# A change to a kernel

A Trainium2 kernel in Tile. Each change is traced through the code before it is run; then its result is given, and at the end why.

## The inputs

From the reference program:

~~~python
D_MODEL = 2048
BATCH = 1
SEQ = 512
DEPTH = 1
CHUNK = 64
MIX_WIDTH = D_MODEL
POOL_WIDTH = MIX_WIDTH // 2
POOL_WINDOWS = (2, 4, 8, 16)
POOL_GROUP = POOL_WIDTH // len(POOL_WINDOWS)
HGRN_WIDTH = MIX_WIDTH - POOL_WIDTH
HGRN_HEAD_DIM = 128
HGRN_HEADS = HGRN_WIDTH // HGRN_HEAD_DIM
IN_WIDTH = POOL_WIDTH + 4 * HGRN_WIDTH
D_FF = 4 * D_MODEL
EPS = 1e-6
kernel_name = "hybrid_pool_hgrn2_sandwich_block"
_drawn_inputs = setup_inputs
def setup_inputs(seed: int = 0) -> dict:
    key = jax.random.key(seed)
    ks = jax.random.split(key, 16)
    f32 = jnp.float32
    nrm = lambda k, s, sc: jax.random.normal(k, s, f32) * sc
    gain = lambda k, s: 1.0 + 0.05 * jax.random.normal(k, s, f32)
    return {
        "x": jax.random.normal(ks[0], (BATCH, SEQ, D_MODEL), f32),
        "w_in": nrm(ks[1], (DEPTH, D_MODEL, IN_WIDTH), D_MODEL ** -0.5),
        "pool_w": nrm(ks[2], (DEPTH, len(POOL_WINDOWS), POOL_GROUP, POOL_GROUP), POOL_GROUP ** -0.5),
        "pool_b": nrm(ks[3], (DEPTH, len(POOL_WINDOWS), POOL_GROUP), 0.02),
        "pool_scale": gain(ks[4], (DEPTH, POOL_WIDTH)),
        "lb_logits": nrm(ks[5], (DEPTH + 1, HGRN_WIDTH), 0.5),
        "hgrn_norm_w": gain(ks[6], (DEPTH, HGRN_WIDTH)),
        "w_out": nrm(ks[7], (DEPTH, MIX_WIDTH, D_MODEL), MIX_WIDTH ** -0.5),
        "norm_mix_pre": gain(ks[8], (DEPTH, D_MODEL)),
        "norm_mix_post": gain(ks[9], (DEPTH, D_MODEL)),
        "norm_mlp_pre": gain(ks[10], (DEPTH, D_MODEL)),
        "norm_mlp_post": gain(ks[11], (DEPTH, D_MODEL)),
        "w_mlp_in": nrm(ks[12], (DEPTH, D_MODEL, D_FF), D_MODEL ** -0.5),
        "w_mlp_out": nrm(ks[13], (DEPTH, D_FF, D_MODEL), D_FF ** -0.5),
    }
def setup_inputs(seed=0):
    import zlib
    import numpy as np
    out = dict(_drawn_inputs(seed))
    spreads = {}
    factors = {'pool_b': 5.34}
    for name, (base, spread) in spreads.items():
        noise = np.random.default_rng([zlib.crc32(name.encode()), seed]).standard_normal(out[name].shape)
        drawn = base * np.exp(spread * noise) if base else spread * noise
        out[name] = __import__('jax').numpy.asarray(drawn.astype(out[name].dtype))
    for name, factor in factors.items():
        out[name] = (out[name] * factor).astype(out[name].dtype)
    return out
~~~

## The kernel

This version passes the check below. Parts that the changes do not touch are left out, as marked.

~~~python
from contextlib import ExitStack
import concourse.bass as bass
import concourse.tile as tile
from concourse import mybir
from concourse.masks import make_identity
from concourse._compat import with_exitstack
F32 = mybir.dt.float32
F32R = mybir.dt.float32r
U32 = mybir.dt.uint32
AF = mybir.ActivationFunctionType
ALU = mybir.AluOpType
AX = mybir.AxisListType
PSUM = bass.MemoryType.PSUM
P = 128
T = 512
NT = T // P
D = 2048
DFF = 8192
HW = 1024
EPS = 1e-6
PAD = 16
LEVELS = (1, 2, 4, 8, 16, 32, 64)
# ... lines 23 to 41 left out
):
# ... lines 43 to 50 left out
    const = ctx.enter_context(tc.tile_pool(name="const", bufs=1))
    small = ctx.enter_context(tc.tile_pool(name="small", bufs=2))
    pairs = ctx.enter_context(tc.tile_pool(name="pairs", bufs=6))
    wraw = ctx.enter_context(tc.tile_pool(name="wraw", bufs=2))
    wspl = ctx.enter_context(tc.tile_pool(name="wspl", bufs=2))
    dram = ctx.enter_context(tc.tile_pool(name="dram", bufs=1, space=bass.MemoryType.DRAM))
    psg_pool = tc.tile_pool(name="psg", bufs=4, space=PSUM)
    psg = psg_pool.__enter__()
    pss_pool = tc.tile_pool(name="pss", bufs=4, space=PSUM)
    pss = pss_pool.__enter__()
    x2_dram = dram.tile([T, D], F32, name="x2_dram")
    h1_dram = dram.tile([DFF // 512, 2, P, 4, 256], F32, name="h1_dram")
    ident = const.tile([P, P], F32, name="ident")
    make_identity(nc, ident)
    ones = const.tile([P, P], F32, name="ones")
    nc.gpsimd.memset(ones, 1.0)
    ones_r = const.tile([P, P], F32R, name="ones_r")
    nc.vector.tensor_copy(ones_r, ones)
    masks = {}
    for m in LEVELS[:-2]:
        nb = 64 // m
        mk = const.tile([P, nb, m], F32, name=f"mask{m}")
# ... lines 73 to 79 left out
    for w in (2, 4, 8, 16):
        e = const.tile([P, w], F32, name=f"edge{w}")
# ... lines 82 to 84 left out
    NV = 56
    vrows = const.tile([NV, P], F32, name="vrows")
    prow = const.tile([16, P], F32, name="prow")
    nc.sync.dma_start(prow, norm_mix_pre[0].rearrange("(r c) -> r c", c=P))
    eps_t = const.tile([P, 1], F32, name="eps_t")
    nc.vector.memset(eps_t, EPS)
    warm = const.tile([P, 1], F32, name="warm")
# ... lines 92 to 102 left out
    vec = const.tile([P, NV], F32, name="vec")
    def vcol(nm, i):
        return vec[:, voff[nm] + i:voff[nm] + i + 1]
    def vcols(nm, n):
        return vec[:, voff[nm]:voff[nm] + n]
    def rsqrt_tiny(dst, m_ap, n):
        s = small.tile([P, n], F32, name="rs_s")
        nc.scalar.activation(out=s, in_=m_ap, func=AF.Sqrt)
        nc.vector.reciprocal(out=dst, in_=s)
        t = small.tile([P, n], F32, name="rs_t")
        nc.vector.tensor_tensor(out=t, in0=dst, in1=dst, op=ALU.mult)
        nc.vector.tensor_tensor(out=t, in0=t, in1=m_ap, op=ALU.mult)
        nc.vector.tensor_scalar(out=t, in0=t, scalar1=-0.5, scalar2=1.5, op0=ALU.mult, op1=ALU.add)
        nc.vector.tensor_tensor(out=dst, in0=dst, in1=t, op=ALU.mult)
    def mean_eps(dst, ss, n):
        nc.vector.tensor_scalar(out=dst, in0=ss, scalar1=1.0 / n, scalar2=EPS, op0=ALU.mult, op1=ALU.add)
    def row_bcast(dst, col):
        dg = small.tile([P, NT, P], F32, tag="junk", name="rb_dg")
        nc.vector.tensor_tensor(out=dg, in0=ident.unsqueeze(1).to_broadcast([P, NT, P]),
                                in1=col.unsqueeze(2).to_broadcast([P, NT, P]), op=ALU.mult)
        yield 2
        ps = pss.tile([P, T], F32, tag="s", name="rb_ps")
        nc.tensor.matmul(ps, ones, dg.rearrange("p a b -> p (a b)"), start=True, stop=True)
        nc.scalar.copy(out=dst, in_=ps)
    class Clock:
        def __init__(self):
            self.tasks = []
        def add(self, gen, wait=0):
            self.tasks.append([wait, gen])
        def tick(self):
            for tk in list(self.tasks):
                if tk[0] > 0:
                    tk[0] -= 1
                if tk[0] == 0:
                    try:
                        tk[0] = next(tk[1])
                    except StopIteration:
                        self.tasks.remove(tk)
        def drain(self):
            while self.tasks:
                self.tick()
    clock = Clock()
    wlist = []
    wtiles = {}
    wnext = {"dma": 0, "split": 0}
    behind = {"dma": [], "split": []}
    def w_dma(pieces=1):
        g = w_dma_gen(pieces)
        if pieces > 1:
            return g
        next(g, None)
    def w_dma_gen(pieces):
# ... lines 155 to 161 left out
        raw = wraw.tile([P, 4, 512], F32, tag="raw", name=f"wr{i}")
# ... lines 163 to 168 left out
    def w_split_gen(pieces):
# ... lines 170 to 176 left out
        hi = wspl.tile([P, 4, 512], F32R, tag="hi", name=f"wh{i}")
        lo = wspl.tile([P, 4, 512], F32R, tag="lo", name=f"wl{i}")
# ... lines 179 to 187 left out
    def w_split(pieces=2):
        for _ in w_split_gen(pieces):
            pass
    def new_pair(nm):
        t = pairs.tile([P, 2, 4, 512], F32R, tag="pp", name=nm)
        return t[:, 0], t[:, 1]
    unit_no = [0]
    late = {}
    def take_unit():
        i = unit_no[0]
        unit_no[0] += 1
        while wnext["split"] <= i:
            w_split()
            w_dma()
        return wtiles.pop(i)
    def block(bank, act, w, j, w_stationary, first, last, kts=range(4)):
        (ah, al), (wh, wl) = act, w
        js = slice(j * P, (j + 1) * P)
        for kt in kts:
# ... lines 207 to 215 left out
    def new_banks(name):
        return [psg.tile([P, 512], F32, tag="g", name=f"{name}_{j}") for j in range(4)]
    def gemm_group(name, acts, w_stationary, evac, feeder=None, merge=0, during=None):
        banks = None
        n = len(acts)
        for ui in range(n - merge):
            act = acts[ui]
            if banks is None:
                banks = new_banks(name)
            if feeder and ui == 0:
# ... lines 226 to 229 left out
                for kt in range(4):
# ... lines 231 to 238 left out
                    for j in range(4):
                        block(banks[j], act, w, j, w_stationary, True, n == 1, kts=(kt,))
                    clock.tick()
                    if kt == 2:
                        next(sp, None)
# ... lines 244 to 250 left out
            for j in range(4):
                block(banks[j], act, w, j, w_stationary, ui == 0, ui == n - 1)
                if ui == n - 1:
                    evac(j, banks[j])
                if feeder and ui < n - 1:
                    feeder(ui + 1, j)
                if j < 2:
                    next(sp, None)
                    if j == 1:
                        w_dma()
                clock.tick()
        if merge:
            ws = []
# ... lines 264 to 270 left out
            for j in range(4):
                for k in range(merge):
                    ui = n - merge + k
                    block(banks[j], acts[ui], ws[k], j, w_stationary, ui == 0, ui == n - 1)
                    if ui == n - 1:
                        evac(j, banks[j])
                    clock.tick()
                    if during:
                        during(j, k)
# ... lines 280 to 288 left out
    NC = DFF // 512
    xT = [new_pair(f"xT{u}") for u in range(4)]
    ss_x = const.tile([P, NT, 4], F32, name="ss_x")
    rstd1 = const.tile([P, NT], F32, name="rstd1")
    rbc = const.tile([P, T], F32, name="rbc")
    hg = tc.tile_pool(name="hg", bufs=1)
    hgp = hg.__enter__()
    xts = []
    for u in range(4):
        xt = hgp.tile([P, NT, 512], F32, tag=("Q", "K", "V", "ST")[u], name=f"xt{u}")
# ... lines 299 to 309 left out
    def keep_warm(n):
        ps = pss.tile([P, P], F32, tag="s", name="warm_ps")
        for _ in range(n):
            nc.tensor.matmul(ps, ident, ones, start=True, stop=True)
    keep_warm(6)
    npre = const.tile([P, 16], F32, name="npre")
    pps = pss.tile([P, 512], F32, tag="s", name="pps")
    nc.tensor.transpose(out=pps[:, :16], in_=prow, identity=ident[:16, :16])
    nc.vector.tensor_copy(npre, pps[:, :16])
    def vec_task():
        vps = pss.tile([P, 512], F32, tag="s", name="vps")
        nc.tensor.transpose(out=vps[:, :NV], in_=vrows, identity=ident[:NV, :NV])
        nc.vector.tensor_copy(vec, vps[:, :NV])
        yield 1
    def feed(pair, kt, srcs, gain):
        ph, pl = pair
        ps = pss.tile([P, 512], F32, tag="s", name="fps")
        for t in range(NT):
            nc.tensor.transpose(out=ps[:, t * P:(t + 1) * P], in_=srcs[t], identity=ident)
        nc.scalar.activation(out=ph[:, kt, :], in_=ps, func=AF.Copy, scale=gain)
        nc.vector.scalar_tensor_tensor(out=pl[:, kt, :], in0=ps, scalar=gain, in1=ph[:, kt, :].bitcast(F32),
                                       op0=ALU.mult, op1=ALU.subtract)
    def feed_x(u, kt):
        feed(xT[u], kt, [xts[u][:, t, kt * P:(kt + 1) * P] for t in range(NT)], npre[:, u * 4 + kt:u * 4 + kt + 1])
    def norm1_task():
        for u in range(4):
            for t in range(NT):
                junk = small.tile([P, 512], F32, tag="junk", name="junk")
                nc.scalar.activation(out=junk, in_=xts[u][:, t, :], func=AF.Square,
                                     accum_out=ss_x[:, t, u:u + 1])
            yield 1
        ssr = small.tile([P, NT], F32, name="ssr")
        nc.vector.tensor_reduce(out=ssr, in_=ss_x, axis=AX.X, op=ALU.add)
        mean_eps(ssr, ssr, D)
        rsqrt_tiny(rstd1, ssr, NT)
        yield from row_bcast(rbc, rstd1)
    lbv = const.tile([P, 8], F32, name="lbv")
    nomlb = const.tile([P, 8], F32, name="nomlb")
    omlb = const.tile([P, 8], F32, name="omlb")
    def lower_bound_task():
        mx = small.tile([P, 8], F32, name="lb_mx")
        e0 = small.tile([P, 8], F32, name="lb_e0")
        e1 = small.tile([P, 8], F32, name="lb_e1")
# ... lines 353 to 364 left out
    def pool_chunk(c, tags):
        st = {}
        UW = PAD + T
        def evac(j, bank):
            if j == 0:
                st["U"] = hgp.tile([P, 4, UW], F32, tag=tags[0], name=f"pu{c}")
                nc.gpsimd.memset(st["U"][:, :, 0:PAD], 0.0)
                st["pw"] = hgp.tile([P, 2, 2, 256], F32, tag="ST", name=f"pw{c}")
                nc.sync.dma_start(st["pw"], pool_w[0, 2 * c:2 * c + 2].rearrange("g (ct p) o -> p g ct o", p=P))
            nc.vector.tensor_tensor(out=st["U"][:, j, PAD:], in0=bank, in1=rbc, op=ALU.mult)
        def task():
            U = st["U"]
            A = hgp.tile([P, 4, UW], F32, tag=tags[1], name=f"pa{c}")
            B = hgp.tile([P, 4, UW], F32, tag=tags[2], name=f"pb{c}")
            def add(dst, src, sh, lo, sl):
                nc.vector.tensor_tensor(out=dst[:, sl, lo:], in0=src[:, sl, lo:], in1=src[:, sl, lo - sh:UW - sh],
                                        op=ALU.add)
            def diff(g, w, s):
                sl = slice(2 * g, 2 * g + 2)
                nc.vector.tensor_tensor(out=s[:, sl, PAD:PAD + w], in0=s[:, sl, PAD:PAD + w],
                                        in1=edge[w].unsqueeze(1).to_broadcast([P, 2, w]), op=ALU.mult)
                nc.vector.scalar_tensor_tensor(out=s[:, sl, PAD:], in0=s[:, sl, PAD:], scalar=1.0 / w,
                                               in1=U[:, sl, PAD:], op0=ALU.mult, op1=ALU.subtract)
            lo2, hi2 = slice(0, 2), slice(2, 4)
            pw = hgp.tile([P, 2, 2, 2, 256], F32R, tag="K", name=f"ps{c}")
# ... lines 390 to 392 left out
            def split(g, sl, s):
                nc.scalar.copy(out=dh[:, sl], in_=s[:, sl, PAD:])
                nc.vector.tensor_tensor(out=dl[:, sl], in0=s[:, sl, PAD:], in1=dh[:, sl].bitcast(F32), op=ALU.subtract)
# ... lines 396 to 419 left out
            for g, (w, s) in enumerate(ws):
                for o in range(2):
                    ps = pss.tile([P, 512], F32, tag="s", name="pps")
# ... lines 423 to 436 left out
    class Hgrn:
        def __init__(self, c):
            self.c = c
        def evac_f(self, j, bank):
            if j == 0:
                self.F = hgp.tile([P, 4, T], F32, tag="F", name=f"F{self.c}")
            nc.vector.tensor_tensor(out=self.F[:, j, :], in0=bank, in1=rbc, op=ALU.mult)
        def gates(self):
            self.K = hgp.tile([P, 4, T], F32, tag="K", name=f"K{self.c}")
# ... lines 446 to 456 left out
        def evac_q(self, j, bank):
            if j == 0:
                self.Q = hgp.tile([P, 4, T], F32, tag="Q", name=f"Q{self.c}")
            nc.vector.tensor_tensor(out=self.Q[:, j, :], in0=bank, in1=rbc, op=ALU.mult)
            if j == 0:
                clock.add(chain(self.scores, self.states), 0)
        def evac_v(self, t, bank):
            if t == 0:
                self.V = hgp.tile([P, NT, 512], F32, tag="V", name=f"V{self.c}")
            nc.scalar.activation(out=self.V[:, t, :], in_=bank, func=AF.Copy, scale=rstd1[:, t:t + 1])
        def evac_g(self, t, bank):
            if t == 0:
                self.G = hgp.tile([P, NT, 512], F32, tag="K", name=f"G{self.c}")
            nc.scalar.activation(out=self.G[:, t, :], in_=bank, func=AF.Sigmoid, scale=rstd1[:, t:t + 1])
        def scores(self):
            F, Q, K = self.F, self.Q, self.K
            self.ST = hgp.tile([P, 4, NT, P], F32, tag="ST", name=f"ST{self.c}")
            sc = hgp.tile([P, 2, 2, 512], F32R, tag="V", name=f"sc{self.c}")
            def col_products(i, a, b):
                pr = small.tile([P, 512], F32, tag="junk", name="pr")
                nc.vector.tensor_tensor(out=pr.rearrange("p (h x) -> p h x", h=a.shape[1]), in0=a, in1=b, op=ALU.mult)
                nc.scalar.copy(out=sc[:, i, 0], in_=pr)
                nc.vector.tensor_tensor(out=sc[:, i, 1], in0=pr, in1=sc[:, i, 0].bitcast(F32), op=ALU.subtract)
            def col_sums(i):
                ps = pss.tile([P, 512], F32, tag="s", name="cps")
                nc.tensor.matmul(ps, ones_r, sc[:, i, 0], start=True, stop=False)
                nc.tensor.matmul(ps, ones_r, sc[:, i, 1], start=False, stop=True)
                return ps
            def diag(h):
                nc.vector.tensor_tensor(out=self.ST[:, h], in0=col_sums(h % 2).rearrange("p (w t) -> p w t", t=P),
                                        in1=ident.unsqueeze(1).to_broadcast([P, NT, P]), op=ALU.mult)
            def halves(x, hp, k):
                return x[:, 2 * hp:2 * hp + 2].rearrange("p h (b two) -> p h b two", two=2)[:, :, :, k]
# ... lines 490 to 503 left out
        def level(self, m, hp):
            nb = 64 // m
            hs = slice(2 * hp, 2 * hp + 2)
            Q, K = self.Q[:, hs], self.K[:, hs]
            ps = pss.tile([P, 2, NT, nb, m], F32, tag="s", name="lps")
# ... lines 509 to 518 left out
        def decay(self, m, hp):
            hs = slice(2 * hp, 2 * hp + 2)
            NB = 2 * T // (2 * m)
            Qv, Kv, Fv = (x[:, hs].rearrange("p h (b two i) -> p (h b) two i", two=2, i=m)
                          for x in (self.Q, self.K, self.F))
            nc.vector.tensor_tensor(out=Qv[:, :, 1, :], in0=Qv[:, :, 1, :],
                                    in1=Fv[:, :, 0, m - 1:m].to_broadcast([P, NB, m]), op=ALU.mult)
            nc.vector.tensor_tensor(out=Kv[:, :, 0, :], in0=Kv[:, :, 0, :],
                                    in1=Fv[:, :, 1, m - 1:m].to_broadcast([P, NB, m]), op=ALU.mult)
            nc.vector.tensor_tensor(out=Fv[:, :, 1, m - 1:m], in0=Fv[:, :, 1, m - 1:m],
                                    in1=Fv[:, :, 0, m - 1:m], op=ALU.mult)
        def merge(self, m, hp, ps):
            nb = 64 // m
            dst = self.ST[:, 2 * hp:2 * hp + 2].rearrange("p h w (b two i) -> p (h w) b two i", two=2, i=m)
            src = ps.rearrange("p (x b i) -> p x b i", b=nb, i=m)
            if m >= 32:
                for b in range(nb):
                    r = slice(2 * m * b, 2 * m * b + m)
                    nc.scalar.copy(out=dst[r, :, b, 1, :], in_=src[r, :, b, :])
            else:
                mk = masks[m].bitcast(U32).unsqueeze(1).to_broadcast([P, 8, nb, m])
                nc.vector.copy_predicated(dst[:, :, :, 1, :], mk, src)
        def states(self):
            self.S = []
            kts = {}
            for h in range(5):
                if h < 4:
                    tp = pss.tile([P, NT, P], F32, tag="s", name="ktps")
                    for w in range(3):
                        nc.tensor.transpose(out=tp[:, w, :], in_=self.K[:, h, w * P:(w + 1) * P], identity=ident)
                    kts[h] = hgp.tile([P, 3, P], F32, tag="KT", bufs=2, name="kt")
                    nc.scalar.copy(out=kts[h], in_=tp[:, 0:3, :])
                if h:
                    g = h - 1
                    kv = pss.tile([P, NT, P], F32, tag="s", name="kvps")
# ... lines 554 to 556 left out
                    S = hgp.tile([P, 3, P], F32, tag=f"S{g}", name=f"S{self.c}_{g}")
                    nc.vector.tensor_copy(S[:, 0, :], kv[:, 0, :])
                    for w in (1, 2):
                        nc.vector.scalar_tensor_tensor(out=S[:, w, :], in0=S[:, w - 1, :],
                                                       scalar=self.F[:, g, w * P + 127:w * P + 128],
                                                       in1=kv[:, w, :], op0=ALU.mult, op1=ALU.add)
                    self.S.append(S)
                yield 1
        def outputs(self):
            c = self.c
            ssh = small.tile([P, 4, NT], F32, name="ssh")
            for h in range(4):
                hs = slice(h * P, (h + 1) * P)
                po = pss.tile([P, NT, P], F32, tag="s", name="po")
                for w in range(NT):
                    nc.tensor.matmul(po[:, w, :], self.ST[:, h, w, :], self.V[:, w, hs], start=True, stop=w == 0)
                    if w:
                        nc.tensor.matmul(po[:, w, :], self.Q[:, h, w * P:(w + 1) * P], self.S[h][:, w - 1, :],
                                         start=False, stop=True)
                nc.vector.tensor_tensor(out=self.G[:, :, hs], in0=po, in1=self.G[:, :, hs], op=ALU.mult)
                sq = small.tile([P, 512], F32, tag="junk", name="junk")
                nc.scalar.activation(out=sq.rearrange("p (w e) -> p w e", e=P), in_=self.G[:, :, hs], func=AF.Square)
                nc.vector.tensor_reduce(out=ssh[:, h, :], in_=sq.rearrange("p (w e) -> p w e", e=P),
                                        axis=AX.X, op=ALU.add)
                yield 1
            rh = small.tile([P, 4, NT], F32, name="rh")
            sf = ssh.rearrange("p a b -> p (a b)")
            mean_eps(sf, sf, P)
            rsqrt_tiny(rh.rearrange("p a b -> p (a b)"), sf, 16)
            ph, pl = new_pair(f"mh{c}")
            mixp[("h", c)] = (ph, pl)
            for h in range(4):
                Gv = self.G[:, :, h * P:(h + 1) * P]
                nc.vector.tensor_tensor(out=Gv, in0=Gv, in1=rh[:, h, :].unsqueeze(2).to_broadcast([P, NT, P]),
                                        op=ALU.mult)
            yield 2
            for h in range(4):
                ps = pss.tile([P, 512], F32, tag="s", name="ops")
                for w in range(NT):
                    nc.tensor.transpose(out=ps[:, w * P:(w + 1) * P], in_=self.G[:, w, h * P:(h + 1) * P],
                                        identity=ident)
                g = vcol("hnw", 4 * c + h)
                nc.scalar.activation(out=ph[:, h, :], in_=ps, func=AF.Copy, scale=g)
                nc.vector.scalar_tensor_tensor(out=pl[:, h, :], in0=ps, scalar=g, in1=ph[:, h, :].bitcast(F32),
                                               op0=ALU.mult, op1=ALU.subtract)
                yield 1
    hgr = [Hgrn(0), Hgrn(1)]
    pe0, pt0 = pool_chunk(0, ("F", "Q", "V"))
    pe1, pt1 = pool_chunk(1, ("F", "Q", "V"))
    evacs = {U0: pe0, U1: pe1}
    for c in range(2):
        evacs[(F0, F1)[c]] = hgr[c].evac_f
        evacs[(Q0, Q1)[c]] = hgr[c].evac_q
        evacs[(V0, V1)[c]] = hgr[c].evac_v
        evacs[(G0, G1)[c]] = hgr[c].evac_g
    def chain(*gens):
        for g in gens:
            yield from g()
    clock.add(norm1_task(), 3)
    clock.add(vec_task(), 9)
    clock.add(lower_bound_task(), 14)
    for ci, c in enumerate(proj_order):
        gemm_group(f"pj{c}", xT, c not in (V0, V1, G0, G1), evacs[c],
                   feeder=feed_x if ci == 0 else None)
        if c == U0:
            clock.add(pt0(), 1)
        elif c == U1:
            clock.add(pt1(), 1)
        elif c in (F0, F1):
            clock.add(hgr[c == F1].gates(), 1)
        elif c in (G0, G1):
            clock.add(hgr[c == G1].outputs(), 1)
    class MixActs:
        order = (("h", 0), ("p", 0), ("h", 1), ("p", 1))
        def __len__(self):
            return 4
        def __getitem__(self, i):
            return mixp[self.order[i]]
    ss_m = const.tile([P, NT, 4], F32, name="ss_m")
    def late_pools():
        clock.drain()
        hg.__exit__(None, None, None)
        yp = ctx.enter_context(tc.tile_pool(name="yp", bufs=2))
        tp2 = ctx.enter_context(tc.tile_pool(name="tp2", bufs=3))
        late["tp2"], late["yp"] = tp2, yp
        ys = [yp.tile([P, 2, D], F32, tag="Y", name=f"Y{k}") for k in range(2)]
        late["Y"] = [ys[t // 2][:, t % 2, :] for t in range(NT)]
        late["wpost"] = tp2.tile([P, D], F32, tag="big", bufs=1, name="wpost")
        nc.gpsimd.dma_start(late["wpost"], norm_mix_post[0:1, :].broadcast_to([P, D]))
        nc.scalar.mul(late["wpost"], late["wpost"], -0.5)
    def row_rstd(t):
        ss = small.tile([P, 1], F32, name="sst")
        m = small.tile([P, 1], F32, name="msq")
        y = small.tile([P, 1], F32, name="rt_y")
        r = small.tile([P, 1], F32, name="rt")
        nc.vector.tensor_reduce(out=ss, in_=ss_m[:, t, :], axis=AX.X, op=ALU.add)
        nc.scalar.activation(out=y, in_=ss, func=AF.Sqrt, scale=1.0 / D, bias=eps_t)
        mean_eps(m, ss, D)
        nc.vector.reciprocal(out=y, in_=y)
        nc.vector.scalar_tensor_tensor(out=r, in0=y, scalar=m, in1=y, op0=ALU.mult, op1=ALU.mult)
        nc.vector.scalar_tensor_tensor(out=r, in0=r, scalar=3.0, in1=y, op0=ALU.subtract, op1=ALU.mult)
        return r
    ss2 = const.tile([P, NT, 4], F32, name="ss2")
    rstd2 = const.tile([P, NT], F32, name="rstd2")
    def residual_task(t):
        Y = late["Y"]
        rt = row_rstd(t)
        for u in range(4):
            us = slice(u * 512, (u + 1) * 512)
            yv = Y[t][:, us]
            nc.vector.scalar_tensor_tensor(out=yv, in0=yv, scalar=rt, in1=late["xr", t][:, us],
                                           op0=ALU.mult, op1=ALU.add)
            if t >= 2 and u == 1:
                yield 2
        nc.gpsimd.dma_start((out2d if t < 3 else x2_dram)[t * P:(t + 1) * P, :], Y[t])
        if t < 2:
            yield 3
            row_square(t)
    def row_square(t):
        for u in range(4):
            junk = small.tile([P, 512], F32, tag="junk", name="junk")
            nc.scalar.activation(out=junk, in_=late["Y"][t][:, u * 512:(u + 1) * 512], func=AF.Square,
                                 accum_out=ss2[:, t, u:u + 1])
    def norm2_task():
        for t in (2, 3):
            row_square(t)
            yield 1
        ssr = small.tile([P, NT], F32, name="ssr")
        nc.vector.tensor_reduce(out=ssr, in_=ss2, axis=AX.X, op=ALU.add)
        mean_eps(ssr, ssr, D)
        rsqrt_tiny(rstd2, ssr, NT)
        yield from row_bcast(rbc, rstd2)
        late["rbc2"] = True
    def load_xr(i):
        xr = pairs.tile([P, 2, D], F32, tag="pp", name=f"xr{i}")
        for k in range(2):
            t = 2 * i + k
            nc.gpsimd.dma_start(xr[:, k], x2d[t * P:(t + 1) * P, :])
            late["xr", t] = xr[:, k]
    def evac_mix(n):
        def f(t, bank):
            if n == 0 and t == 0:
                late_pools()
            yv = late["Y"][t][:, n * 512:(n + 1) * 512]
            junk = small.tile([P, 512], F32, tag="junk", name="junk")
            nc.scalar.activation(out=junk, in_=bank, func=AF.Square, accum_out=ss_m[:, t, n:n + 1])
            nc.vector.tensor_tensor(out=yv, in0=bank, in1=late["wpost"][:, n * 512:(n + 1) * 512], op=ALU.mult)
            if n == 3:
                clock.add(residual_task(t), 0)
        return f
    NP = DFF // 1024
    ORDER = (1, 2, 5, 3, 6, 7, 4)
    slots = [(g, i, q) for g in range(2 * NP) for i in ORDER for q in range(2)]
    X, YZ, HI, LO, A = {}, {}, {}, {}, {}
    def w_block(g, a, b, q):
        if g < NP:
            w, r0, c0 = w1, (2 * (a - 1) + q) * 512, (2 * g + b - 1) * 512
        else:
            w, r0, c0 = w2, (2 * (g - NP) + a - 1) * 512, (2 * q + b - 1) * 512
        return w[r0:r0 + 512, c0:c0 + 512].rearrange("(kt p) c -> p kt c", p=P)
    def load_x(x):
        if x < 4 * NP:
            nc.sync.dma_start(X[x % 3], w_block(x // 2, 1, 1, x % 2))
    def load_yz(n):
        if n < 8 * NP:
            g, k = divmod(n, 4)
            nc.sync.dma_start(YZ[n % 2], w_block(g, 2, 1 + k // 2, k % 2))
    def split_gen(k):
        if k >= len(slots):
            return
        g, i, q = slots[k]
        x, n = 2 * g + q, 4 * g + q + (0 if i == 2 else 2)
        raw, hi, lo = X[x % 3] if i in (1, 5, 6, 4) else YZ[n % 2], HI[k % 2], LO[k % 2]
        for h in range(2):
            ks = slice(2 * h, 2 * h + 2)
            nc.scalar.copy(out=hi[:, ks, :], in_=raw[:, ks, :])
            nc.vector.tensor_tensor(out=lo[:, ks, :], in0=raw[:, ks, :], in1=hi[:, ks, :].bitcast(F32),
                                    op=ALU.subtract)
            if h == 0:
                yield
        more = {1: (1, 2), 5: (2, 2), 6: (2, 1), 3: (1, 2)}.get(i)
        if more:
            nc.gpsimd.dma_start(raw, w_block(g, *more, q), accum_op=ALU.add)
        elif i == 4:
            load_x(x + 3)
        else:
            load_yz(n + 2)
    def w_split_all(k):
        for _ in split_gen(k):
            pass
    def begin_x(x):
        X[x] = wraw.tile([P, 4, 512], F32, tag="raw", name=f"X{x}")
        load_x(x)
    def new_act(i, pool=None, tag="pp"):
        A[i] = (pool or pairs).tile([P, 2, 8, 256], F32R, tag=tag, name=f"a{i}")
    def split_in(i, q, src, neg=False):
        a = A[i][:, :, 4 * q:4 * q + 4]
        if neg:
            nc.scalar.activation(out=a[:, 0], in_=src, func=AF.Copy, scale=-1.0)
            nc.vector.scalar_tensor_tensor(out=a[:, 1], in0=src, scalar=-1.0, in1=a[:, 0].bitcast(F32),
                                           op0=ALU.mult, op1=ALU.subtract)
        else:
            nc.scalar.copy(out=a[:, 0], in_=src)
            nc.vector.tensor_tensor(out=a[:, 1], in0=src, in1=a[:, 0].bitcast(F32), op=ALU.subtract)
    def to_sum(dst, src, op):
        nc.vector.tensor_tensor(out=dst, in0=dst, in1=src, op=op)
    RM = {}
    def raw_in(tp, kh, q):
        if (tp, kh) == (2, 2):
            if q not in RM:
                RM[q] = tp2.tile([P, 4, 256], F32, tag="tmp", bufs=3, name=f"A22{q}")
            return RM[q]
        return RM[tp, kh][:, 4 * q:4 * q + 4]
    def feed_in(tp, u, engine):
        dst = raw_in(tp, 1 + u // 2, u % 2)
        for k2 in range(2):
            ps = pss.tile([P, 2, 256], F32, tag="s", name="fps")
            for k in range(2):
                c = u * 512 + (2 * k2 + k) * P
                for t in range(2):
                    nc.tensor.transpose(out=ps[:, k, t * P:(t + 1) * P],
                                        in_=late["Y"][2 * tp - 2 + t][:, c:c + P], identity=ident)
            g0 = u * 4 + 2 * k2
            if engine == "act":
                for k in range(2):
                    nc.scalar.activation(out=dst[:, 2 * k2 + k], in_=ps[:, k], func=AF.Copy,
                                         scale=vcol("mpre", g0 + k))
            else:
                gain = vec[:, voff["mpre"] + g0:voff["mpre"] + g0 + 2].unsqueeze(2).to_broadcast([P, 2, 256])
                nc.vector.tensor_tensor(out=dst[:, 2 * k2:2 * k2 + 2], in0=ps, in1=gain, op=ALU.mult)
    def during_mix(j, k):
        if (j, k) == (2, 1):
            for x in range(2):
                if x not in X:
                    begin_x(x)
            yx = pairs.tile([P, 2, 2048], F32, tag="pp", name="YX")
            X[2], YZ[1] = (yx[:, h].rearrange("p (a b) -> p a b", a=4) for h in range(2))
            ru = pairs.tile([P, 2, 8, 256], F32, tag="pp", name="RU")
            RM[1, 1] = yx[:, 0].rearrange("p (a b) -> p a b", a=8)
            RM[2, 1], RM[1, 2] = ru[:, 0], ru[:, 1]
            load_yz(1)
            new_act(1)
            feed_in(1, 0, "act")
            split_in(1, 0, raw_in(1, 1, 0))
        elif (j, k) == (3, 0):
            HI[0] = wspl.tile([P, 4, 512], F32R, tag="hi", name="mh0")
            LO[0] = wspl.tile([P, 4, 512], F32R, tag="lo", name="ml0")
            w_split_all(0)
    behind["dma"] = [lambda: begin_x(0), lambda: begin_x(1)]
    for n in range(4):
        if n == 2:
            load_xr(0)
            load_xr(1)
        last = n == 3
        gemm_group(f"om{n}", MixActs(), False, evac_mix(n), merge=2 if last else 0,
                   during=during_mix if last else None)
    tp2, yp = late["tp2"], late["yp"]
    YZ[0] = tp2.tile([P, 4, 512], F32, tag="big", bufs=1, name="YZ0")
    load_yz(0)
    HI[1] = wspl.tile([P, 4, 512], F32R, tag="hi", name="mh1")
    LO[1] = wspl.tile([P, 4, 512], F32R, tag="lo", name="ml1")
    ps_in = [psg.tile([P, 512], F32, tag="g", name=f"mi{k}") for k in range(4)]
    PA, PG = ps_in[0:2], ps_in[2:4]
    def spl(i, q, tp, kh, neg=False):
        return lambda: split_in(i, q, raw_in(tp, kh, q), neg)
    def acc(dst, src, op, q):
        return lambda: to_sum(raw_in(*dst, q), raw_in(*src, q), op)
    def s7(q):
        return acc((1, 1), (2, 1), ALU.subtract, q)
    def s1(q):
        return acc((2, 1), (2, 2), ALU.subtract, q)
    def s2(q):
        return acc((2, 2), (1, 1), ALU.add, q)
    def s3(q):
        return acc((1, 2), (2, 2), ALU.subtract, q)
    def feed_step(tp, u, engine):
        return lambda: feed_in(tp, u, engine)
    plan = {
        0: ([feed_step(1, 1, "act"), spl(1, 1, 1, 1)], [feed_step(1, 2, "dve")]),
        1: ([lambda: new_act(2), spl(2, 0, 1, 2)], [feed_step(1, 3, "act")]),
        2: ([spl(2, 1, 1, 2), feed_step(2, 0, "dve")], [feed_step(2, 2, "act"), s7(0)]),
        3: ([lambda: new_act(5), s1(0), spl(5, 0, 2, 1), feed_step(2, 1, "dve")], [feed_step(2, 3, "act"), s7(1), lambda: clock.add(norm2_task(), 0)]),
        4: ([s1(1), spl(5, 1, 2, 1), lambda: new_act(4), spl(4, 0, 2, 2)], [s2(0), s3(0)]),
        5: ([lambda: new_act(6, yp, "Y"), spl(6, 0, 2, 2, True), lambda: new_act(3, yp, "Y"), spl(3, 0, 1, 2)],
            [spl(4, 1, 2, 2), s2(1), s3(1)]),
        6: ([spl(3, 1, 1, 2)], [spl(6, 1, 2, 2, True)]),
        8: ([lambda: new_act(7), spl(7, 0, 1, 1)], []),
        9: ([spl(7, 1, 1, 1)], []),
        10: ([lambda: load_x(2)], []),
    }
    def products_in(k, hook):
        g, i, q = slots[k]
        main = PA if i in (1, 6, 7, 4) else PG
        a, hi, lo = A[i], HI[k % 2], LO[k % 2]
        first = i in (1, 2, 5) and q == 0
        mk = [(m, kt) for m in range(4) for kt in range(4)]
        if k == 0:
            mk.sort(key=lambda x: x[1])
        for n, (m, kt) in enumerate(mk):
            r = a[:, :, 4 * q + kt]
            ms = slice(m * P, (m + 1) * P)
            st, sp = first and kt == 0, q == 1 and kt == 3
            if g:
                o = main[m // 2][:, m % 2].rearrange("p (a b) -> p a b", a=2)
                nc.tensor.matmul(o, hi[:, kt, ms], r, start=st, stop=False, skip_group_check=True)
                nc.tensor.matmul(o[:, 0], lo[:, kt, ms], r[:, 0], start=False, stop=sp, skip_group_check=True)
            else:
                o = main[m // 2][:, (m % 2) * 256:(m % 2) * 256 + 256]
                for oi, (l, x) in enumerate(((hi, 0), (hi, 1), (lo, 0))):
                    nc.tensor.matmul(o, l[:, kt, ms], r[:, x], start=st and oi == 0 and m % 2 == 0,
                                     stop=sp and oi == 2, skip_group_check=True)
            if n % 4 == 3:
                hook(n // 4)
    tmp = {}
    def new_tmp(i):
        tmp[i] = tp2.tile([P, 4, 256], F32, tag="tmp", bufs=3, name=f"t{i}")
    def finish_in(i, tp, c):
        t = tmp[i]
        rb = rbc[:, (tp - 1) * 256:tp * 256].unsqueeze(1).to_broadcast([P, 4, 256])
        nc.vector.scalar_tensor_tensor(out=t, in0=t, scalar=0.0, in1=rb, op0=ALU.max, op1=ALU.mult)
        yield
        nc.scalar.activation(out=t, in_=t, func=AF.Square)
        nc.gpsimd.dma_start(h1_dram[c, tp - 1], t)
    def run_ends():
        for e in list(ends):
            if next(e, "end") == "end":
                ends.remove(e)
    def evac_in(k, h):
        g, i, q = slots[k]
        if q == 0:
            return
        def half(banks, s_):
            if s_ is None:
                return banks[h].rearrange("p (a b) -> p a b", a=2)
            return banks[h][:, :, s_ * 256:(s_ + 1) * 256]
        def add(j, banks, sign=ALU.add, parts=(0, 1)):
            t = tmp[j][:, 2 * h:2 * h + 2]
            for s_ in (parts if g else (None,)):
                nc.vector.tensor_tensor(out=t, in0=t, in1=half(banks, s_), op=sign)
        def take(j, banks):
            nc.scalar.copy(out=tmp[j][:, 2 * h:2 * h + 2], in_=half(banks, 0 if g else None))
            if g:
                add(j, banks, parts=(1,))
        if h == 0 and i in (1, 5, 6, 4):
            new_tmp(i)
        if i == 1:
            take(1, PA)
        elif i == 2:
            add(1, PG)
        elif i == 5:
            take(5, PG)
        elif i == 6:
            take(6, PA)
            t = tmp[6][:, 2 * h:2 * h + 2]
            nc.vector.tensor_tensor(out=t, in0=half(PG, 0 if g else None), in1=t, op=ALU.subtract)
            if g:
                add(6, PG, parts=(1,))
        elif i == 7:
            add(5, PA, ALU.subtract)
        elif i == 4:
            take(4, PA)
        if h == 1:
            if i == 2:
                ends.append(finish_in(1, 1, 2 * g))
            elif i == 6:
                ends.append(finish_in(6, 1, 2 * g + 1))
            elif i == 7:
                ends.append(finish_in(5, 2, 2 * g + 1))
            elif i == 4:
                ends.append(finish_in(4, 2, 2 * g))
    ends = []
    M = {}
    n_in = 14 * NP
    last_in = n_in - 14
    def begin_out(d):
        if d == 1:
            M["r"] = pairs.tile([P, 2, 2, 4, 256], F32, tag="pp", name="r")
            load_r(0)
        elif d == 3:
            M["12"] = pairs.tile([P, 2, 2, 4, 256], F32R, tag="pp", name="o12")
            AO[1], AO[2] = M["12"][:, 0], M["12"][:, 1]
        elif d == 5:
            t = pairs.tile([P, 2, 2, 4, 256], F32R, tag="pp", name="o53")
            AO[5], AO[3] = t[:, 0], t[:, 1]
        elif d == 7:
            M["y1"] = yp.tile([P, 2, D], F32, tag="Y", name="YT1")
        elif d == 9:
            M["y2"] = yp.tile([P, 2, D], F32, tag="Y", name="YT2")
        elif d == 11:
            t = pairs.tile([P, 2, 2, 4, 256], F32R, tag="pp", name="o67")
            AO[6], AO[7] = t[:, 0], t[:, 1]
        elif d == 13:
            t = pairs.tile([P, 2, 2, 4, 256], F32R, tag="pp", name="o4")
            AO[4] = t[:, 0]
    AO = {}
    def load_r(p):
        if p < NP:
            for h in range(2):
                nc.sync.dma_start(M["r"][:, h].rearrange("p a j t -> p a (j t)"),
                                  h1_dram[2 * p + h].rearrange("a p j t -> p a (j t)"))
    def r_block(tp, kh):
        return M["r"][:, kh - 1, tp - 1]
    def split_a(i, src):
        a = AO[i]
        nc.scalar.copy(out=a[:, 0], in_=src)
        nc.vector.tensor_tensor(out=a[:, 1], in0=src, in1=a[:, 0].bitcast(F32), op=ALU.subtract)
    SO = {}
    def sum_a(dst, a, b, op):
        if dst not in SO:
            SO[dst] = tp2.tile([P, 4, 256], F32, tag="tmp", bufs=3, name=f"S{dst}")
        nc.vector.tensor_tensor(out=SO[dst], in0=a if a is not None else SO[1 - dst],
                                in1=b if b is not None else SO[1 - dst], op=op)
    def act_steps(p):
        return [
            (1, 2, lambda: split_a(1, r_block(1, 1))),
            (2, 4, lambda: split_a(2, r_block(1, 2))),
            (0, 0, lambda: sum_a(0, r_block(2, 1), r_block(2, 2), ALU.subtract)),
            (5, 6, lambda: split_a(5, SO[0])),
            (0, 0 if p else 14, lambda: sum_a(1, None, r_block(1, 1), ALU.subtract)),
            (0, 0, lambda: sum_a(0, r_block(1, 2), None, ALU.add)),
            (3, 8, lambda: split_a(3, SO[0])),
            (6, 10, lambda: split_a(6, SO[1])),
            (0, 0, lambda: sum_a(1, r_block(1, 1), r_block(2, 1), ALU.subtract)),
            (7, 12, lambda: split_a(7, SO[1])),
            (4, 14, lambda: (split_a(4, r_block(2, 2)), load_r(p + 1))),
        ]
    pend = []
    for p in range(NP):
        for n, (i, free, f) in enumerate(act_steps(p)):
            pend.append((p, i, f, n_in + 14 * p + max(free - 14, -8 + n)))
    ready = set()
    def run_pend(k, most=2):
        for _ in range(most):
            if pend and pend[0][3] <= k:
                p, i, f, _at = pend.pop(0)
                f()
                if i:
                    ready.add((p, i))
    for k in range(n_in):
        g = slots[k][0]
        before, amid = plan.get(k, ([], []))
        def hook(n):
            if n == 0:
                if "rbc2" in late:
                    run_ends()
            if n == 1:
                for f in amid:
                    f()
                evac_in(k, 0)
        w_split_all(k + 1)
        for f in before:
            f()
        products_in(k, hook)
        evac_in(k, 1)
        run_pend(k, 1)
        clock.tick()
        if k >= last_in:
            begin_out(k - last_in)
        if k == 13:
            assert "rbc2" in late
            pss_pool.__exit__(None, None, None)
            psg_pool.__exit__(None, None, None)
            psm_pool = tc.tile_pool(name="psm", bufs=1, space=PSUM, reuse_waits="tile")
            psm = psm_pool.__enter__()
            ps_in = [psm.tile([P, 2, 512], F32, name=f"ps{q}") for q in range(4)]
            PA, PG = ps_in[2:4], ps_in[0:2]
    run_ends()
    run_ends()
    psm_pool.__exit__(None, None, None)
    pso = ctx.enter_context(tc.tile_pool(name="pso", bufs=1, space=PSUM, reuse_waits="tile"))
    al = [pso.tile([P, 2, 512], F32, name="al0")] + [[pso.tile([P, 512], F32, name=f"al1{h}") for h in range(2)]]
    ga = [pso.tile([P, 2, 512], F32, name=f"ga{q}") for q in range(2)]
    def products(k):
        g, i, q = slots[k]
        bank = (al if i in (1, 6, 7, 4) else ga)[q]
        a, hi, lo = AO[i], HI[k % 2], LO[k % 2]
        hk = [(h, kt) for kt in range(4) for h in range(2)]
        if k == len(slots) - 1:
            hk.sort()
        for h, kt in hk:
            ts = slice(h * P, (h + 1) * P)
            for oi, (l, r) in enumerate(((0, hi), (0, lo), (1, hi))):
                nc.tensor.matmul(bank[h] if type(bank) is list else bank[:, h, :], a[:, l, kt, ts], r[:, kt, :],
                                 start=i in (1, 2, 5) and kt == 0 and oi == 0,
                                 stop=kt == 3 and oi == 2, skip_group_check=True)
    TARGET = {1: (1, 1, 1), 2: (1, 1, 1), 5: (2, 2, 1), 3: (1, 2, 1), 6: (1, 2, -1), 7: (2, 2, -1), 4: (2, 1, 1)}
    FIRST, LAST = (1, 5, 3, 4), (2, 6, 7, 4)
    def y_rows(t):
        return M["y1" if t < 2 else "y2"][:, t % 2]
    def evac_out(k):
        g, i, q = slots[k]
        bank = (al if i in (1, 6, 7, 4) else ga)[q]
        tp, b, sign = TARGET[i]
        n = 2 * q + b - 1
        cs = slice(n * 512, (n + 1) * 512)
        yv = M["y1" if tp == 1 else "y2"][:, :, cs]
        final = g == 2 * NP - 1 and i in LAST
        end = k == len(slots) - 1
        op = ALU.add if sign > 0 else ALU.subtract
        for hs in [slice(h, h + 1) for h in range(2)] if type(bank) is list else [slice(0, 2)]:
            src = bank[hs.start].unsqueeze(1) if type(bank) is list else bank
            if g == NP and i in FIRST:
                nc.scalar.copy(out=yv[:, hs], in_=src)
                continue
            nc.vector.tensor_tensor(out=yv[:, hs], in0=yv[:, hs], in1=src, op=op)
            if not final:
                continue
            def rest(hs=hs):
                for h in range(hs.start, hs.stop):
                    t = 2 * tp - 2 + h
                    junk = small.tile([P, 512], F32, tag="junk", name="junk")
                    nc.scalar.activation(out=junk, in_=yv[:, h], func=AF.Square, accum_out=ss_m[:, t, n:n + 1])
                yw = M["yw", n][:, hs] if ("yw", n) in M and tp == 2 else yv[:, hs]
                wp = M["wpost"][:, cs].unsqueeze(1).to_broadcast([P, hs.stop - hs.start, 512])
                nc.vector.tensor_tensor(out=yw, in0=yv[:, hs], in1=wp, op=ALU.mult)
            if end:
                rest()
                for f in finish_steps(2 + hs.start):
                    f()
            else:
                later.append(rest)
    later = []
    def finish_steps(t):
        rt = []
        y = y_rows(t)
        rows = slice(t * P, (t + 1) * P)
        def part(c0, c1, engine):
            src = M["yw", c0 // 512][:, t % 2] if t >= 2 and c1 - c0 == 512 and ("yw", c0 // 512) in M else y[:, c0:c1]
            if engine == "act":
                nc.scalar.activation(out=y[:, c0:c1], in_=src, func=AF.Copy, scale=rt[0])
            elif t == 2:
                nc.vector.tensor_scalar(out=y[:, c0:c1], in0=src, scalar1=rt[0], scalar2=None, op0=ALU.mult)
            else:
                nc.vector.scalar_tensor_tensor(out=y[:, c0:c1], in0=src, scalar=rt[0], in1=M["xs"][:, c0:c1],
                                               op0=ALU.mult, op1=ALU.add)
        def store(c0, c1):
            if t < 3:
                nc.gpsimd.dma_start(out2d[rows, c0:c1], y[:, c0:c1], accum_op=ALU.add)
            else:
                nc.sync.dma_start(out2d[rows, c0:c1], y[:, c0:c1])
        def step(*parts):
            def f():
                if not rt:
                    rt.append(row_rstd(t))
                for c0, c1, engine in parts:
                    part(c0, c1, engine)
                store(parts[0][0], parts[-1][1])
            return f
        if t < 2:
            return [step((0, 1024, "act")), step((1024, 2048, "act"))]
        if t == 2:
            return [step((0, 512, "act"), (512, 1024, "act")), step((1024, 1536, "dve"), (1536, 2048, "dve"))]
        return [step((0, 512, "dve"), (512, 1024, "dve")), step((1024, 1536, "dve")), step((1536, 2048, "dve"))]
    def load_xs(t, tl):
        M["xs"] = tl
        nc.sync.dma_start(tl, x2_dram[t * P:(t + 1) * P, :])
    def flat(tl):
        return tl.rearrange("p a b c -> p (a b c)")
    base = len(slots) - 14
    steps = []
    for k in range(n_in, len(slots)):
        g, i, q = slots[k]
        assert (g - NP, i) in ready
        products(k)
        w_split_all(k + 1)
        for f in later:
            f()
        later.clear()
        run_pend(k)
        d = k - base
        if d == -1:
# ... lines 1128 to 1131 left out
        elif d == 4:
            assert not pend
            load_xs(3, flat(M["r"][:, 0]))
            for n in (0, 2):
                M["yw", n] = tp2.tile([P, 2, 512], F32, tag="tmp", bufs=3, name=f"yw{n}")
# ... lines 1137 to 1143 left out
_INS = ['x', 'w_in', 'pool_w', 'pool_b', 'pool_scale', 'lb_logits', 'hgrn_norm_w', 'w_out',
        'norm_mix_pre', 'norm_mix_post', 'norm_mlp_pre', 'norm_mlp_post', 'w_mlp_in', 'w_mlp_out']
def kernel(**inputs):
# ... lines 1147 to 1151 left out
    for name in _INS:
        a = np.ascontiguousarray(inputs[name])
        arrays[f"in_{name}"] = a
        args.append(nc.dram_tensor(f"in_{name}", a.shape, mybir.dt.from_np(a.dtype), kind="ExternalInput").ap())
    args.append(nc.dram_tensor("out_0", (1, T, D), F32, kind="ExternalOutput").ap())
# ... lines 1157 to 1161 left out
~~~

## The check

Each version is built for the chip and then run in the instruction-level simulator with its race detector on. The run must end, and the outputs must be finite and agree with the reference within bounds. A version can fail by a data race, a semaphore race, a deadlock, NaN or inf, wrong values, a read of memory that it has not written, or a refusal by the build. The simulator fills memory that was never written with NaN and refuses most reads of bytes that still belong to an earlier tile. Tile gives a tile its slot at its first write; tiles of one tag take their slots in the order in which the code first writes them, while other ready work may be reordered; a deadlock over slots is found when the kernel is built. The race detector takes semaphore waits and drains, with what follows from them, as order. Queue order serves between TensorE's matmuls and transposes, except in the row-tile case below; on another engine it does not order a compute instruction's write after an earlier compute instruction's read, whatever the distance. It also counts as data races, when nothing orders them, two engines on one PSUM bank and 32-partition quadrant, reads included; two matmuls from different row tiles of one tiling mode into one bank and quadrant; and two Pool instructions in which different Q7 cores both read or both write the same 16 partitions, the cores being counted from each operand's start partition. A wait on an engine's compute instruction covers its earlier compute instructions. Most reads of SBUF or PSUM bytes last written under another tensor's name are refused, padding included.

## Change 1, to the kernel above

~~~diff
--- before.py
+++ after.py
@@ -669,7 +669,7 @@
             if t >= 2 and u == 1:
                 yield 2
         nc.gpsimd.dma_start((out2d if t < 3 else x2_dram)[t * P:(t + 1) * P, :], Y[t])
-        if t < 2:
+        if t < 1:
             yield 3
             row_square(t)
     def row_square(t):
@@ -678,7 +678,7 @@
             nc.scalar.activation(out=junk, in_=late["Y"][t][:, u * 512:(u + 1) * 512], func=AF.Square,
                                  accum_out=ss2[:, t, u:u + 1])
     def norm2_task():
-        for t in (2, 3):
+        for t in (1, 2, 3):
             row_square(t)
             yield 1
         ssr = small.tile([P, NT], F32, name="ssr")
@@ -833,9 +833,9 @@
         return lambda: feed_in(tp, u, engine)
     plan = {
         0: ([feed_step(1, 1, "act"), spl(1, 1, 1, 1)], [feed_step(1, 2, "dve")]),
-        1: ([lambda: new_act(2), spl(2, 0, 1, 2)], [feed_step(1, 3, "act")]),
+        1: ([lambda: new_act(2), spl(2, 0, 1, 2)], [feed_step(1, 3, "act"), lambda: clock.add(norm2_task(), 0)]),
         2: ([spl(2, 1, 1, 2), feed_step(2, 0, "dve")], [feed_step(2, 2, "act"), s7(0)]),
-        3: ([lambda: new_act(5), s1(0), spl(5, 0, 2, 1), feed_step(2, 1, "dve")], [feed_step(2, 3, "act"), s7(1), lambda: clock.add(norm2_task(), 0)]),
+        3: ([lambda: new_act(5), s1(0), spl(5, 0, 2, 1), feed_step(2, 1, "dve")], [feed_step(2, 3, "act"), s7(1)]),
         4: ([s1(1), spl(5, 1, 2, 1), lambda: new_act(4), spl(4, 0, 2, 2)], [s2(0), s3(0)]),
         5: ([lambda: new_act(6, yp, "Y"), spl(6, 0, 2, 2, True), lambda: new_act(3, yp, "Y"), spl(3, 0, 1, 2)],
             [spl(4, 1, 2, 2), s2(1), s3(1)]),
@@ -1000,16 +1000,16 @@
                 if "rbc2" in late:
                     run_ends()
             if n == 1:
+                evac_in(k, 0)
                 for f in amid:
                     f()
-                evac_in(k, 0)
         w_split_all(k + 1)
         for f in before:
             f()
+        clock.tick()
         products_in(k, hook)
         evac_in(k, 1)
         run_pend(k, 1)
-        clock.tick()
         if k >= last_in:
             begin_out(k - last_in)
         if k == 13:
~~~

### Trace

1. Hunks in order.
 - `residual_task`: only t=0 keeps `yield 3; row_square(t)`; t=1 ends after its store.
 - `norm2_task`: squares rows 1, 2, 3 (reads `Y`, tag Y; writes `ss2[:, t, u]`, junk tiles).
 - `plan`: the `clock.add(norm2_task(), 0)` moves from k=3 amid to k=1 amid.
 - `hook(1)`: `evac_in(k, 0)` now precedes the amid steps (tag tmp, banks PA/PG).
 - The main loop: `clock.tick()` moves from after `products_in` to after the `before` list.

2. Ticks of the residual tasks. The last mix group ticks at (j,k) = (0,0), (0,1), ... (3,1), and `evac_mix(3)` adds task t just before tick (t,1).
 - t=0 runs at (0,1), then squares at (2,0).
 - t=1 runs all four u at (1,1), stores, and ends with StopIteration, which `self.tasks.remove(tk)` handles.
 - t=2 does u=0,1 at (2,1), then u=2,3 at (3,1).
 - t=3 does u=0,1 at (3,1) and yields 2. The new tick at k=0 takes it to 1; at k=1 it runs u=2,3 and stores to `x2_dram`.
 The first reader of Y[3] is `feed_step(2, 0, "dve")` in k=2's before list, which is traced after that.

3. Is every `ss2` column written before the reduce? The task is added in `hook(1)` of k=1, after k=1's tick. k=2 squares row 1, k=3 row 2, k=4 row 3. At k=5 it runs `tensor_reduce(out=ssr, in_=ss2...)`, `rsqrt_tiny` and the `dg` product, then yields 2. k=6 counts to 1, and k=7 runs the ones matmul and the copy to `rbc`. Row 0 was written in the mix phase. All 16 columns exist; rows 1, 2 and 3 of Y are final by k=1's tick.

4. Tag Y has two slots, and `new_act(6, yp, "Y")` and `new_act(3, yp, "Y")` sit in k=5's before list. Could a late square of Y hold a slot that a6 or a3 waits on? The last square is traced at k=4's tick, and the last feed (`feed_step(2, 3, "act")`) at k=3. The k=5 tick reads only `ss2`. No accessor of Y0 or Y1 follows a6's first write, so no cycle forms there.

5. `rbc` timing. `late["rbc2"]` is now set at k=7 before `products_in`, so `hook(0)` of k=7 already calls `run_ends()`. The slots run k=0,1 for i=1; 2,3 for i=2; 4,5 for i=5; 6,7 for i=3. `ends` then holds `finish_in(1, 1, 0)` from `evac_in(3, 1)`. Its first step reads `rbc` after the copy in trace order, and Tile adds the RAW wait. At k=8 it squares and stores to `h1_dram`. The `add(1, PG)` halves at k=3 are complete by then. `assert "rbc2" in late` at k=13 holds.

6. Does the swap in `hook(1)` change the tmp order (bufs=3)? k=1: `evac_in` makes t1; amid there uses no tmp. k=2: q=0 returns; `feed_step(2, 2)` makes A220. k=3: `evac_in` only adds into t1; `feed_step(2, 3)` makes A221. k=5: t5 is the fourth, now traced before `spl(4, 1, 2, 2), s2(1), s3(1)`. Those touch A221, not A220.
 A220's last reader is `spl(6, 0, 2, 2, True)` in k=5's before list, after `s2(0), s3(0)` at k=4. Its slot can thus come free without anything after t5; t1 and A221 are still live. ACT's copy into t5 waits for that release and for PE's m=0,1 of k=5, both earlier work. k=9's t6 takes A221's slot, last read at k=6. The order of the writes is unchanged, and so is the closure.

7. Is PSUM half 0 complete at the earlier evac? For k≥1 the list is m-major, so n=7 ends m=0,1, which is `main[0]`. At k=0 the kt-sorted order is harmless, since q=0 returns. `evac_in` and its banks stay at the same PE point; only the neighbours on ACT and DVE change. The rb_ps matmul goes to a pss bank, separate from psg, so its start cannot clear PA/PG; the Trainium skill's PSUM page confines that clearing to one bank's touched quadrants.

8. Tag pp. xr1 is last read in residual 3's second half at k=1. a2 is written just before that, but mixp h1/p1 are finished at the end of the merge. a1 took an unmerged unit's slot; a5 (k=3) and a4 (k=4) follow the k=1 tick. No allocation waits on a later access.

9. Junk (bufs=2): `dg` is written at k=5 and read at k=7, with no other junk allocation printed between; the row squares are before it. Each operand keeps its engine and shape; nothing new is formed. Left-out lines of `gemm_group` hold steps of earlier units only, as far as printed.

10. Weighing. The riskiest new access is t5's first write ahead of the k=5 amid steps; it is closed by `spl(6, 0, 2, 2, True)` being in the before list. The moved squares close at k=4, ahead of the Y reuse. Forecast: the version should pass.

Verdict before the run: it passes the check (chance of passing: 88 in 100).

### Result

The version passed the check. It also gave the right result on a Trainium2 chip.

## Why change 1 passed

A near version deadlocked:

~~~text
DeadlockException: Deadlock detected!
Tile a3_5120 (needed by I-5121, InstTensorCopy from kernel.py::759) is waiting for a slot of tag 'Y' of pool 'yp' (bufs=2); all of that tag's slots are held by Y1_3826, a6_5117.
If the tiles on a line above must be live at the same time, raise bufs= for their tag or give some of them another tag.
  line 1158, in kernel: with tile.TileContext(nc) as tc:
~~~

From that version to this one:

~~~diff
--- before.py
+++ after.py
@@ -834,7 +834,6 @@
     plan = {
         0: ([feed_step(1, 1, "act"), spl(1, 1, 1, 1)], [feed_step(1, 2, "dve")]),
-        1: ([lambda: new_act(2), spl(2, 0, 1, 2)], [feed_step(1, 3, "act")]),
-        2: ([spl(2, 1, 1, 2), feed_step(2, 0, "dve")],
-            [feed_step(2, 2, "act"), s7(0), lambda: clock.add(norm2_task(), 0)]),
+        1: ([lambda: new_act(2), spl(2, 0, 1, 2)], [feed_step(1, 3, "act"), lambda: clock.add(norm2_task(), 0)]),
+        2: ([spl(2, 1, 1, 2), feed_step(2, 0, "dve")], [feed_step(2, 2, "act"), s7(0)]),
         3: ([lambda: new_act(5), s1(0), spl(5, 0, 2, 1), feed_step(2, 1, "dve")], [feed_step(2, 3, "act"), s7(1)]),
         4: ([s1(1), spl(5, 1, 2, 1), lambda: new_act(4), spl(4, 0, 2, 2)], [s2(0), s3(0)]),
~~~

The weak place is tag `Y` of pool `yp`, with two slots. `plan[5]`'s before list writes `new_act(6, yp, "Y")` and `new_act(3, yp, "Y")` there, so the squares of Y0 (rows 0, 1) and Y1 (rows 2, 3), which are on the same engine as those first writes and keep the written order here, must be traced earlier. `norm2_task` now squares three rows, one per tick, and the tick follows the before list. The line that keeps it right is `lambda: clock.add(norm2_task(), 0)` in `plan[1]`: the squares fall at k=2, 3 and 4, and k=5 reads only `ss2`.

The near version added the task in `plan[2]`. Its squares fell at k=3, 4 and 5, with `row_square(3)` on Y1 traced after a3's first write. That fits the message: a6 had a slot, Y1 held the other, and a3 waited. The message names the waiting instruction, an `InstTensorCopy` that first writes a3 (the copy in `split_in`), and the tiles that hold the slots. It does not name row 3's square, but by the printed code that is the only access of Y1 traced after a3's first write.

The kernel before the change added the task in `plan[3]`, but squared only rows 2 and 3 and ticked after `products_in`, at k=3 and k=4. The deciding rule, that where an engine keeps the written order a new tile cannot get a slot that only a later instruction on the same engine frees, fits the message.

The trace in hindsight. Step 4 decided it: the last square is traced at k=4's tick, ahead of a6 and a3 in k=5's before list. The near version's deadlock, one tick later, confirms that this was the margin. Recounted: row 3's residual ends at k=1, the squares run at k=2, 3 and 4, the reduce at k=5, and `rbc` is written at k=7. Step 10 names t5's first write as the riskiest access, while the near version broke on tag Y; the order for t5 still holds, since A220's last read is `spl(6, 0, 2, 2, True)`. The pass settles the slot orders of tags tmp, pp and junk for this build. Step 9 leaned on unprinted lines of `gemm_group`, and said so.

To carry over. When a stepped task gains a step, or its tick moves across a list that allocates tiles, count the tick at which its last read of the old tile is traced, and check that it comes before the first write of the tile that reuses the slot.
